# A change to a kernel

A Trainium2 kernel in Tile for eight cores. Each change is traced through the code before it is run; then its result is given, and at the end why.

## The inputs

From the reference program:

~~~python
D_MODEL = 2048
BATCH = 1
SEQ = 512
DEPTH = 1
N_MIXERS = 4
N_HEADS = 16
HEAD_DIM = D_MODEL // N_HEADS
MLA_HEADS = 16
MLA_Q_LORA = 512
MLA_KV_LORA = 512
MLA_NOPE = 128
MLA_ROPE = 64
MLA_V = 128
ROPE_THETA = 10000.0
HGRN_EXPAND = 128
HGRN_HEADS = D_MODEL // HGRN_EXPAND
HGRN_KDIM = HGRN_EXPAND
HGRN_VDIM = D_MODEL // HGRN_HEADS
HGRN_CHUNK = 64
Q_BLOCK = 128
MOBA_BLOCK = 256
MOBA_TOPK = 3
MOBA_Q_CHUNK = 16
D_FF = 4 * D_MODEL
ALPHA = float((2 * DEPTH) ** 0.25)
BETA = float((8 * DEPTH) ** -0.25)
LN_EPS = 1e-5
RMS_EPS = 1e-6
N_MLA_LAYERS = len(range(0, DEPTH, N_MIXERS))
N_HGRN_LAYERS = len(range(1, DEPTH, N_MIXERS))
N_SB_LAYERS = len(range(2, DEPTH, N_MIXERS))
N_MOBA_LAYERS = len(range(3, DEPTH, N_MIXERS))
kernel_name = "hybrid_mla_hgrn2_stickbreak_moba_deepnorm"
F32 = jnp.float32
_drawn_inputs = setup_float32
def setup_float32(seed: int = 0) -> dict:
    key = jax.random.key(0)
    ks = jax.random.split(key, 20)
    def dense(k, shape, fan_in, scale=1.0):
        return jax.random.normal(k, shape, F32) * (scale * fan_in ** -0.5)
    def gain(k, shape):
        return 1.0 + 0.05 * jax.random.normal(k, shape, F32)
    D = D_MODEL
    mla_in_w = MLA_Q_LORA + MLA_KV_LORA + MLA_ROPE
    return {
        "x": jax.random.normal(ks[0], (BATCH, SEQ, D), F32),
        "mla_w_in": dense(ks[1], (N_MLA_LAYERS, D, mla_in_w), D),
        "mla_q_norm": gain(ks[2], (N_MLA_LAYERS, MLA_Q_LORA)),
        "mla_kv_norm": gain(ks[3], (N_MLA_LAYERS, MLA_KV_LORA)),
        "mla_w_uq": dense(ks[4], (N_MLA_LAYERS, MLA_Q_LORA, MLA_HEADS * (MLA_NOPE + MLA_ROPE)), MLA_Q_LORA),
        "mla_w_ukv": dense(ks[5], (N_MLA_LAYERS, MLA_KV_LORA, MLA_HEADS * (MLA_NOPE + MLA_V)), MLA_KV_LORA),
        "mla_w_o": dense(ks[6], (N_MLA_LAYERS, MLA_HEADS * MLA_V, D), MLA_HEADS * MLA_V, BETA),
        "hgrn_w_in": dense(ks[7], (N_HGRN_LAYERS, D, 4 * D), D),
        "hgrn_lb_logits": 0.1 * jax.random.normal(ks[8], (DEPTH, D), F32),
        "hgrn_o_norm": gain(ks[9], (N_HGRN_LAYERS, D)),
        "hgrn_w_o": dense(ks[10], (N_HGRN_LAYERS, D, D), D, BETA),
        "sb_w_in": dense(ks[11], (N_SB_LAYERS, D, 3 * D), D),
        "sb_w_o": dense(ks[12], (N_SB_LAYERS, D, D), D, BETA),
        "moba_w_in": dense(ks[13], (N_MOBA_LAYERS, D, 3 * D), D),
        "moba_w_o": dense(ks[14], (N_MOBA_LAYERS, D, D), D, BETA),
        "ln_g": gain(ks[15], (DEPTH, 2, D)),
        "ln_b": 0.02 * jax.random.normal(ks[16], (DEPTH, 2, D), F32),
        "mlp_w1": dense(ks[17], (DEPTH, D, D_FF), D),
        "mlp_w2": dense(ks[18], (DEPTH, D_FF, D), D_FF, BETA),
    }
def setup_float32(seed=0):
    import zlib
    import numpy as np
    out = dict(_drawn_inputs(seed))
    spreads = {}
    factors = {'mla_q_norm': 8.0, 'mla_kv_norm': 8.0}
    for name, (base, spread) in spreads.items():
        noise = np.random.default_rng([zlib.crc32(name.encode()), seed]).standard_normal(out[name].shape)
        drawn = base * np.exp(spread * noise) if base else spread * noise
        out[name] = __import__('jax').numpy.asarray(drawn.astype(out[name].dtype))
    for name, factor in factors.items():
        out[name] = (out[name] * factor).astype(out[name].dtype)
    return out
def setup_inputs():
    return {k: jnp.asarray(v).astype(jnp.bfloat16) for k, v in setup_float32(0).items()}
~~~

## The kernel

This version passes the check below. Parts that the changes do not touch are left out, as marked.

~~~python
from functools import partial
import ml_dtypes
import numpy as np
import concourse.bass as bass
from concourse import mybir
BF = mybir.dt.bfloat16
F32 = mybir.dt.float32
F16 = mybir.dt.float16
ACT = mybir.ActivationFunctionType
ALU = mybir.AluOpType
AX = mybir.AxisListType
ET = mybir.EngineType
G8 = [list(range(8))]
ALPHA = float(2 ** 0.25)
LN_EPS = 1e-5
RMS_EPS = 1e-6
SCALE = float(192 ** -0.5)
CORES = ("core_a", "core_b", "hbm")
def input_shard_spec():
    return {
        "x": (None, "core_a", None),
        "mla_w_uq": (None, None, CORES),
        "mla_w_ukv": (None, None, CORES),
        "mla_w_o": (None, None, CORES),
        "mlp_w1": (None, None, CORES),
        "mlp_w2": (None, CORES, None),
    }
def rope_tables():
    inv = 1.0 / (10000.0 ** (np.arange(0, 64, 2, dtype=np.float32) / np.float32(64)))
    ang = np.arange(512, dtype=np.float32)[:, None] * inv[None, :].astype(np.float32)
    c, s = np.cos(ang).T, np.sin(ang).T
    return c, s
def kernel(tc, ins, outs):
# ... lines 34 to 41 left out
    ):
        def bank(dt=F32, n=512):
            return pp.tile([128, n], dt, name="bank", tag="bank")
        def sb(shape, dt, name, tag=None):
            return wp.tile(shape, dt, name=name, **({"tag": tag} if tag else {}))
# ... lines 47 to 50 left out
        bf = ml_dtypes.bfloat16
        blk_np = ((pr[:, None] // 8 == pr[None, :] // 8) / 2048.0).astype(np.float32)
        sel8_np = (pr[None, :] % 8 == np.arange(8)[:, None]).astype(bf)
        rc, rs = rope_tables()
        tab_np = np.stack([rc, rs], 1).astype(np.float16)
# ... lines 56 to 61 left out
        nc.vector.memset(ones[:], 1.0)
        ident = sb([128, 128], BF, "ident")
        nc.gpsimd.affine_select(out=ident[:], in_=ones[:], compare_op=ALU.is_equal, fill=0.0, base=0, pattern=[[-1, 128]], channel_multiplier=1)
        permq = sb([128, 128], BF, "permq")
        iv, pv = (a[:].rearrange("p (a s j) -> p a s j", a=2, s=2) for a in (ident, permq))
        mask = sb([128, 128], BF, "mask")
        nc.gpsimd.affine_select(out=mask[:], in_=junk[:, 0:128], compare_op=ALU.is_ge, fill=-1e30, base=0, pattern=[[-1, 128]], channel_multiplier=1)
        xs = [sb([128, 2048], BF, f"x{t}", f"yb{t}") for t in range(2)]
        win = sb([128, 16, 256], BF, "win", "hid")
        wrope = sb([128, 16, 16], BF, "wrope")
        w_in = ins["mla_w_in"][0].rearrange("(k p) c -> p k c", p=128)
        tabd = nc.inline_tensor(tab_np)
        for t in range(2):
            nc.sync.dma_start(out=xs[t][:], in_=x[0, t * 128:(t + 1) * 128, :])
        for i in range(4):
            nc.sync.dma_start(out=win[:, 4 * i:4 * i + 4, :], in_=w_in[:, 4 * i:4 * i + 4, bass.ds(quarter * 256, 256)])
        vec = sb([40, 128], BF, "vec")
        vecO = sb([2, 128], BF, "vecO")
        rows = lambda a: a.rearrange("(k p) -> k p", p=128)
        nc.scalar.dma_start(out=vec[0:4, :], in_=rows(ins["mla_q_norm"][0]))
        nc.scalar.dma_start(out=vec[4:8, :], in_=rows(ins["mla_kv_norm"][0]))
        nc.scalar.dma_start(out=vec[8:24, :], in_=rows(ins["ln_g"][0, 0]))
        nc.scalar.dma_start(out=vec[24:40, :], in_=rows(ins["ln_b"][0, 0]))
        wuq = sb([128, 4, 384], BF, "wuq", "wuq")
        nc.sync.dma_start(out=wuq[:], in_=ins["mla_w_uq"][0].rearrange("(k p) c -> p k c", p=128))
        nc.sync.dma_start(out=wrope[:], in_=w_in[:, :, bass.ds(quarter * 16 + 1024, 16)])
        tab32 = sb([32, 2, 512], F16, "tab32", "obuf")
        nc.sync.dma_start(out=tab32[:], in_=tabd[:])
        ktab = sb([128, 2, 2, 64], F16, "ktab", "rowsT")
        ktabd = nc.inline_tensor(ktab_np)
        nc.sync.dma_start(out=ktab[:], in_=ktabd[:])
        wkv = sb([128, 4, 512], BF, "wkv", "wkv")
        nc.sync.dma_start(out=vecO[:], in_=rows(ins["ln_g"][0, 0])[bass.ds(pid * 2, 2), :])
        def const(shape, dt, name, arr, tag=None):
            t = sb(shape, dt, name, tag)
            d = nc.inline_tensor(arr, name=name + "_d")
            nc.gpsimd.dma_start(out=t[:], in_=d[:])
            return t
        sel8 = const([8, 128], BF, "sel8", sel8_np)
        gbs = sb([8, 4, 256], BF, "gbs")
        for i, n in enumerate(("ln_g", "ln_b")):
            nc.gpsimd.dma_start(out=gbs[:, i::2, :], in_=ins[n][0].rearrange("i (b f) -> b i f", b=8))
        rep = const([32, 2, 128], F16, "rep", rep_np)
        epsr = sb([128, 1], F32, "epsr")
        nc.vector.memset(epsr[:], RMS_EPS)
        epsl = sb([128, 1], F32, "epsl")
        nc.vector.memset(epsl[:], LN_EPS)
        big = sb([128, 4 * 2048], BF, "big")
        ag1 = [big[:, i * 2048:(i + 1) * 2048].bitcast(F16).rearrange("p (r f) -> p r f", r=8) for i in range(2)]
        krw = big[:, 4096:4352].bitcast(F16).rearrange("p (r f) -> p r f", r=8)
        xcT = sb([128, 2, 512], BF, "xcT")
        oT = [[sb([128, 8, 256], BF, f"oT{H}{h}") for h in range(2)] for H in range(2)]
        zTx = [sb([128, 8, 258], BF, f"zT0{c}") for c in range(2)]
        zT = [[a[:, :, 0:256] for a in zTx], [a[:] for a in oT[0]]]
        ob = [zT[t // 2][t % 2] for t in range(4)]
        rq = sb([128, 8, 2], F32, "rq")
        rx = [sb([128, 8, 4], F32, f"rx{H}") for H in range(2)]
        nN = oT[1][0][:, 0:4, :]
        shared = [big[:], xcT[:], rq[:]] + [b[:] for q in oT for b in q] + [a for a in zT[0]] + [b[:] for b in rx]
        wo = sb([128, 16, 256], BF, "wo")
        w1 = sb([128, 16, 1024], BF, "w1")
        w2 = sb([128, 8, 2048], BF, "w2")
        wor = ins["mla_w_o"][0].rearrange("(k p) c -> p k c", p=128)
        w1r = ins["mlp_w1"][0].rearrange("(k p) c -> p k c", p=128)
        w2r = ins["mlp_w2"][0].rearrange("(k p) c -> p k c", p=128)
        with (
            tc.collective(replica_groups=G8, shared_outs=shared, sems=32) as cc,
            tc.manual_schedule(engines={ET.PE, ET.Activation, ET.DVE, ET.Pool, ET.SP}),
        ):
            S = iter(cc.sems)
            def send(dst, src, how, **kw):
                s = next(S)
                inc = cc.remote_dma_broadcast_einops(dst, src, remote_sem=s, **how, **kw)
                return lambda: cc.wait_inc(s, inc, acquire=[dst])
            AG = {"repeat": "R p f -> S p R f"}
            arrive = {}
            def gate(dst, src):
                nc.vector.tensor_copy(dst, src)
            for i in range(2):
                nc.gpsimd.tensor_copy(pv[:, :, i], iv[:, :, 1 - i])
            krz = sb([128, 2, 512], F16, "krz")
            nc.gpsimd.memset(krz[:], 0.0)
            def warm(n):
                b = bank()
                for i in range(n):
                    nc.tensor.matmul(b[:], ones[:, 0:128], junk[:], start=True, stop=True)
            warm(7)
            gbx = sb([128, 4, 256], BF, "gbx")
            def gains2():
                for i in range(2):
                    b = bank()
                    nc.tensor.matmul(b[:], sel8[:], gbs[:, 2 * i:2 * i + 2, :].rearrange("p i f -> p (i f)"), start=True, stop=True)
                    nc.scalar.activation(gbx[:, 2 * i:2 * i + 2, :].rearrange("p i f -> p (i f)"), b[:], ACT.Copy, scale=ALPHA if i == 0 else 1.0)
            xT = sb([128, 16, 256], BF, "xT", "xT2")
            for t in range(2):
                for g in range(2):
                    b = bank(BF, 1024)
                    for i in range(8):
                        nc.tensor.transpose(b[:, i * 128:(i + 1) * 128], xs[t][:, (g * 8 + i) * 128:(g * 8 + i + 1) * 128], ident[:])
                    (nc.vector.tensor_copy if g == 0 else nc.scalar.copy)(
                        xT[:, g * 8:(g + 1) * 8, t * 128:(t + 1) * 128], b[:].rearrange("p (k c) -> p k c", k=8))
            bt = bank(BF, 1024)
            nc.tensor.transpose(bt[:, 0:40], vec[:], ident[0:40, 0:40])
            gv = sb([128, 42], F32, "gv")
            nc.vector.tensor_copy(gv[:, 0:40], bt[:, 0:40])
            for c in range(2):
                nc.vector.tensor_copy(zTx[c][:, :, 256:258].rearrange("p k i -> p i k"), gv[:, 8:40].rearrange("p (i k c) -> p c i k", i=2, c=2)[:, c])
            gains2()
            xo = sb([128, 16, 64], BF, "xo", "xo")
            nc.vector.tensor_copy(xo[:], xT[:, :, bass.ds((pid_dve % 4) * 64, 64)])
            p1 = sb([128, 2, 256], F16, "p1", "p1")
            gown = sb([128, 2], F32, "gown")
            nc.vector.tensor_copy(gown[:], gv[:, bass.ds((pid_dve % 4) * 2, 2)])
            sq = sb([128, 2, 256], BF, "sq", "sq")
            hps = [bank(), bank()]
            def mm1(c, ks):
                for k in ks:
                    nc.tensor.matmul(hps[c][:, 0:256], win[:, k, c * 128:(c + 1) * 128], xT[:, k, :], start=k == 0, stop=k == 15)
            def send_h(c):
                nc.scalar.activation(p1[:, c, :], hps[c][:, 0:256], ACT.Copy, scale=gown[:, c:c + 1])
                arrive["ag1", c] = send(ag1[c], p1[:, c, :], AG)
                nc.scalar.activation(sq[:, c, :], hps[c][:, 0:256], ACT.Square)
            mm1(0, range(0, 8))
            mm1(1, range(0, 4))
# ... lines 186 to 188 left out
            send_h(1)
            b = bank()
            for t in range(2):
                for k in range(16):
                    nc.tensor.matmul(b[:, t * 16:(t + 1) * 16], xT[:, k, t * 128:(t + 1) * 128], wrope[:, k, :], start=k == 0, stop=k == 15)
            krp = sb([128, 32], F16, "krp")
            nc.vector.tensor_copy(krp[:], b[:, 0:32])
            arrive["kr"] = send(krw, krp[:], AG)
            for i in range(2):
                nc.gpsimd.tensor_copy(wkv[:, i, 0:1], junk[:, 0:1])
                nc.sync.dma_start(out=wkv[:, i::2, :], in_=ins["mla_w_ukv"][0].rearrange("(k p) c -> p k c", p=128)[:, i::2, :])
            tab = sb([128, 2, 512], F16, "tab", "tab")
            tb = []
# ... lines 202 to 213 left out
            def load_w1(ch, i):
                sl = (slice(None), slice(8 * i, 8 * i + 8), slice(ch * 512, ch * 512 + 512))
                nc.sync.dma_start(out=w1[sl], in_=w1r[sl])
# ... lines 217 to 233 left out
            def token_scales():
                s8 = tp.tile([128, 4, 2], F32, name="s8")
                nc.vector.tensor_tensor(s8[:], rq[:, 0:8:2, :], rq[:, 1:8:2, :], ALU.add)
                nc.scalar.activation(s8[:], s8[:], ACT.Ln, bias=epsr[:], scale=1.0 / 512)
                nc.scalar.activation(rst[:].rearrange("p a b t -> p (a b) t"), s8[:], ACT.Exp, scale=-0.5)
                nc.vector.tensor_scalar(rsq[:], rst[:, :, 0, :], SCALE, None, ALU.mult)
            banks = {}
            def group(key, lhs, rhs, ks):
                if key not in banks:
                    banks[key] = bank()
                for k in ks:
                    nc.tensor.matmul(banks[key][:, 0:256], lhs(k), rhs(k), start=k == 0, stop=k == 3)
            every = (0, 2, 1, 3)
            def q_nope(H, ks=every):
                for h in range(2):
                    group(("qn", H, h), lambda k: wuq[:, k, h * 192:h * 192 + 128], lambda k: lora(0, k, H), ks)
            def q_nope2(H):
                for h in range(2):
                    nc.scalar.copy(qn[:, h, cols(H)], banks["qn", H, h][:, 0:256])
            def q_rope(H, ks=every):
                group(("qr", H), lambda k: wqr[:, k], lambda k: lora(0, k, H), ks)
            def q_rope2(H):
                b = banks["qr", H]
                t1 = tp.tile([128, 256], F32, name="tq0", bufs=1)
                t2 = tp.tile([128, 256], F16, name="tq1", bufs=1)
                nc.vector.tensor_tensor(t2[:], b[:, 0:256], tab[:, 1, cols(H)], ALU.mult)
                nc.vector.tensor_tensor(t1[:], b[:, 0:256], tab[:, 0, cols(H)], ALU.mult)
                banks["tq", H] = t1, t2
            def q_rope3(H):
                t1, t2 = banks["tq", H]
                b = bank()
                nc.tensor.matmul(b[:, 0:256], permq[:], t2[:], start=True, stop=True)
                nc.vector.tensor_tensor(qr[:, cols(H)], b[:, 0:256], t1[:], ALU.add)
            rks = {}
            dgk = {}
            def k_scale(H, eng):
                for t in range(2):
                    dgk[H, t] = tp.tile([128, 128], F16, name="dgk", bufs=4)
                    eng.tensor_scalar(dgk[H, t][:], ident[:], rst[:, H, 1, t:t + 1], None, ALU.mult)
            def k_scale2(H):
                b = bank()
                for t in range(2):
                    nc.tensor.matmul(b[:, t * 128:(t + 1) * 128], ones[:], dgk[H, t][:], start=True, stop=True)
                rks[H] = tp.tile([128, 256], F32, name="rk")
                nc.scalar.copy(rks[H][:], b[:, 0:256])
            def k_nope(H, ks=every):
                for h in range(2):
                    group(("kn", H, h), lambda k: wkv[:, k, h * 256:h * 256 + 128], lambda k: lora(1, k, H), ks)
            def k_nope2(H):
                for h in range(2):
                    nc.vector.tensor_tensor(kn[:, h, cols(H)], banks["kn", H, h][:, 0:256], rks[H][:], ALU.mult)
            rot = {}
            def k_rope(H, eng):
                raw = krw[:, H * 4:H * 4 + 4, :].rearrange("p q c -> p (q c)")
                if H == 0:
# ... lines 289 to 300 left out
            def k_rope2(H):
                b = bank()
                for t in range(2):
                    nc.tensor.matmul(b[:, t * 128:(t + 1) * 128], rot[H][:, t].rearrange("p h c -> p (h c)"), ident[:], start=True, stop=True)
                for h in range(2):
                    p = slice(h * 64, h * 64 + 64)
                    nc.scalar.copy(krz[p, h, cols(H)], b[p, 0:256])
            def values(H, ts=range(2)):
                for t in ts:
                    b = bank()
                    for k in range(4):
                        nc.tensor.matmul(b[:, 0:256], lora(1, k, H)[:, t * 128:(t + 1) * 128],
                                         wkv[:, k, :].rearrange("p (h s c) -> p s h c", h=2, s=2)[:, 1], start=k == 0, stop=k == 3)
                    nc.scalar.activation(vv[:, H * 2 + t, :], b[:, 0:256], ACT.Copy, scale=rst[:, H, 1, t:t + 1])
# ... lines 315 to 317 left out
            def att1(h, t):
                n = (t + 1) * 128
                H = t // 2
# ... lines 321 to 324 left out
                nm = tp.tile([128, 1], F32, name="nm", bufs=3)
                nc.vector.reduce_max(nm[:], b[:, 0:n], AX.X, negate=True)
                nms = tp.tile([128, 1], F32, name="nms", bufs=3)
                r = rsq[:, H, t % 2:t % 2 + 1]
                nc.vector.tensor_tensor(nms[:], nm[:], r, ALU.mult)
                P = tp.tile([128, 512], F16, name="P", bufs=4)
                l = tp.tile([128, 1], F32, name="l", bufs=4)
                nc.scalar.activation(P[:, 0:n], b[:, 0:n], ACT.Exp, bias=nms[:], scale=r, accum_out=l[:])
                att[h, t] = P, l
            def att_d(h, t):
                P, l = att[h, t]
                rl = tp.tile([128, 1], F32, name="rl", bufs=4)
                nc.vector.reciprocal(rl[:], l[:])
                dg = tp.tile([128, 128], F16, name="dg", bufs=4)
                nc.vector.tensor_scalar(dg[:], ident[:], rl[:], None, ALU.mult)
                att[h, t] = P, dg
            def att2(h, ts, copy):
                b = bank()
                n = 0
                for t in ts:
                    P, dg = att[h, t]
                    for k in range(t + 1):
                        nc.tensor.matmul(b[:, n:n + 128], P[:, k * 128:(k + 1) * 128], dg[:], start=True, stop=True)
                        n += 128
                PT = tp.tile([128, 512], F16, name="PT", bufs=4)
                copy(PT[:, 0:n], b[:, 0:n])
                n = 0
                for t in ts:
                    att[h, t] = PT[:, n:n + (t + 1) * 128]
                    n += (t + 1) * 128
            def att3(h, t):
                PT = att[h, t]
                H = t // 2
                if t % 2 == 0:
                    po[H, h] = bank()
                o = po[H, h][:, (t % 2) * 128:(t % 2) * 128 + 128]
                for k in range(t + 1):
                    nc.tensor.matmul(o, vv[:, k, h * 128:(h + 1) * 128], PT[:, k * 128:(k + 1) * 128], start=k == 0, stop=k == t)
                if t % 2 == 1:
                    nc.scalar.copy(obuf[:, H, h, :], po[H, h][:, 0:256])
                    arrive["o", H, h] = send(oT[H][h][:], obuf[:, H, h, :], AG)
            py = {}
            xg = sb([128, 2, 512], F32, "xg")
            def residual1():
                arrive["xc"]()
                for c in range(2):
                    nc.vector.tensor_scalar(xg[:, c, :], xcT[:, c, :], gv[:, 40 + c:41 + c], ALPHA, ALU.mult, ALU.mult)
            def proj(H, h):
                for c in range(2):
                    if h == 0:
                        py[H, c] = bank()
                    for R in range(8):
                        nc.tensor.matmul(py[H, c][:, 0:256], wo[:, 2 * R + h, c * 128:(c + 1) * 128], oT[H][h][:, R, :],
                                         start=h == 0 and R == 0, stop=h == 1 and R == 7)
# ... lines 379 to 381 left out
            def resid(H):
                cols = slice(H * 256, H * 256 + 256)
                for c in range(2):
                    nc.vector.scalar_tensor_tensor(zg[:, c, cols], py[H, c][:, 0:256], gv[:, 40 + c:41 + c], xg[:, c, cols], ALU.mult, ALU.add)
                    arrive["z", H, c] = send(zT[H][c], zg[:, c, cols], AG)
            def resid2(H):
                cols = slice(H * 256, H * 256 + 256)
                for c in range(2):
                    nc.vector.scalar_tensor_tensor(z[:, c, cols], xcT[:, c, cols], ALPHA, py[H, c][:, 0:256], ALU.mult, ALU.add)
                    nc.scalar.activation(zs[:, c, cols], z[:, c, cols], ACT.Square)
            def stats(H):
                b = bank()
                for t in range(2):
                    m = slice(H * 256 + t * 128, H * 256 + t * 128 + 128)
                    for i, src in enumerate((z, zs)):
                        for c in range(2):
                            nc.tensor.matmul(b[:, t * 2 + i:t * 2 + i + 1], src[:, c, m], ones[:, 0:1], start=c == 0, stop=c == 1)
                nc.vector.tensor_copy(st[:, H, :], b[:, 0:4])
                arrive["st", H] = send(rx[H][:], st[:, H, :], AG)
            mr = sb([128, 2, 2, 4], F32, "mr")
            msB = sb([128, 2, 2, 256], F16, "msB", "tab")
            dgm = sb([128, 2, 2, 128], F16, "dgm", "rowsT")
            def stats2(H):
                arrive["st", H]()
                s4 = tp.tile([128, 2, 2], F32, name="s4")
                nc.vector.tensor_reduce(s4[:].rearrange("p a b -> p (a b)"), rx[H][:].rearrange("p r f -> p f r"), AX.X, ALU.add)
                mean = mr[:, H, :, 0]
                nc.vector.tensor_scalar(mean, s4[:, :, 0], 1.0 / 2048, None, ALU.mult)
                m2 = tp.tile([128, 2], F32, name="m2")
                nc.vector.tensor_tensor(m2[:], mean, mean, ALU.mult)
                var = tp.tile([128, 2], F32, name="var")
                nc.vector.scalar_tensor_tensor(var[:], s4[:, :, 1], 1.0 / 2048, m2[:], ALU.mult, ALU.subtract)
                lv = tp.tile([128, 2], F32, name="lv")
                nc.scalar.activation(lv[:], var[:], ACT.Ln, bias=epsl[:])
                nc.scalar.activation(mr[:, H, :, 3], lv[:], ACT.Exp, scale=0.5)
                nc.scalar.activation(mr[:, H, :, 1], lv[:], ACT.Exp, scale=-0.5)
                nc.scalar.activation(mr[:, H, :, 2], lv[:], ACT.Exp, scale=-1.0)
                for i in range(2):
                    for t in range(2):
                        nc.vector.tensor_scalar(dgm[:, i, t, :], ident[:], mr[:, H, t, 3 * i:3 * i + 1], 2.0 * i - 1.0, ALU.mult, ALU.mult)
            def stats3(H):
                b = bank()
                for i in range(2):
                    for t in range(2):
                        nc.tensor.matmul(b[:, i * 256 + t * 128:i * 256 + t * 128 + 128], ones[:], dgm[:, i, t, :], start=True, stop=True)
                nc.scalar.copy(msB[:, H].rearrange("p i c -> p (i c)"), b[:])
            cs = sb([128, 8, 2], F32, "cs")
            hid = sb([128, 8, 512], BF, "hid", "hid")
            pm = {}
            def up(H, g, c, Rs=range(8), hook=None):
                fs = range(4 * g, 4 * g + 4)
                n = 258 if H == 0 else 256
                src = zTx[c] if H == 0 else zT[1][c]
                if c == 0:
                    if Rs[0] == 0:
                        for f in fs:
                            pm[H, f] = bank()
                    for R in Rs:
                        for f in fs:
                            nc.tensor.matmul(pm[H, f][:, 0:n], w1[:, 2 * R, f * 128:(f + 1) * 128], src[:, R, :], start=R == 0, stop=False)
                    return
                for f in fs:
                    for R in range(8):
                        nc.tensor.matmul(pm[H, f][:, 0:n], w1[:, 2 * R + 1, f * 128:(f + 1) * 128], src[:, R, :], start=False, stop=R == 7)
                    if H == 0:
                        nc.vector.tensor_copy(cs[:, f, :], pm[H, f][:, 256:258])
                    if hook and f < fs[2]:
                        continue
                    if hook and f == fs[2]:
                        hook()
                        finish(H, f - 2)
                        finish(H, f - 1)
                    finish(H, f)
            def finish(H, f):
                t1 = tp.tile([128, 256], F32, name="t1")
                nc.vector.scalar_tensor_tensor(t1[:], msB[:, H, 0, :], cs[:, f, 0:1], pm[H, f][:, 0:256], ALU.mult, ALU.add)
                t2 = tp.tile([128, 256], BF, name="t2")
                nc.vector.scalar_tensor_tensor(t2[:], msB[:, H, 1, :], cs[:, f, 1:2], t1[:], ALU.mult, ALU.add)
                rl = tp.tile([128, 256], BF, name="relu", bufs=2)
                nc.scalar.activation(rl[:], t2[:], ACT.Relu)
                nc.gpsimd.tensor_tensor(hid[:, f, H * 256:H * 256 + 256], rl[:], rl[:], ALU.mult)
            def normed(H):
                for t in range(2):
                    b = bank(BF, 1024)
                    for c in range(2):
                        nc.tensor.transpose(b[:, c * 128:(c + 1) * 128], z[:, c, H * 256 + t * 128:H * 256 + t * 128 + 128], ident[:])
                    nc.vector.tensor_scalar(nn[:, H * 2 + t, :], b[:, 0:256], mr[:, H, t, 0:1], mr[:, H, t, 1:2], ALU.subtract, ALU.mult)
            ah = sb([128, 4, 256], BF, "ah", "xo")
            def residual2():
                w = send(nN, nn, {"rearrange": "R (S j) t f -> S (j R) t f"})
                w()
                bc = lambda i: gbx[:, i:i + 1, :].to_broadcast([128, 4, 256])
                nc.vector.tensor_tensor(ah[:], nN, bc(0), ALU.mult)
                nc.vector.tensor_tensor(ah[:], ah[:], bc(1), ALU.add)
            ybs = {}
            rbh = [[big[:, t * 2048 + hf * 1024:t * 2048 + hf * 1024 + 1024].rearrange("p (r f) -> p r f", r=8) for hf in range(2)] for t in range(4)]
            rbq = [rbh[3][1].rearrange("p r f -> p (r f)")[:, i * 512:(i + 1) * 512].rearrange("p (r f) -> p r f", r=8) for i in range(2)]
            w2v = w2[:].rearrange("p k (b s f) -> p k s b f", b=8, s=2)
            w2q = w2[:].rearrange("p k (b s q f) -> p k s q b f", b=8, s=2, q=2)
            def down(t, after={}):
                yb = sb([128, 2, 1024], BF, f"yb{t}", ("yb0", "yb1", "xT2")[t % 3])
                s = mr[:, t // 2, t % 2, 2:3]
                how = {"rearrange": "R (S j) (b f) -> S (j b) R f"}
                for c in range(4):
                    hf, bh = c // 2, c % 2
                    fine = t == 3 and hf == 1
                    if fine and bh == 1:
                        for i, (lo, n) in enumerate(((0, 4), (4, 2), (6, 2))):
                            b = bank()
                            for f in range(8):
                                nc.tensor.matmul(b[:, 0:n * 64], hid[:, f, t * 128:(t + 1) * 128], w2q[:, f, 1, 1, lo:lo + n, :], start=f == 0, stop=f == 7)
                            o = yb[:, 1, 512 + lo * 64:512 + lo * 64 + n * 64]
                            if i == 1:
                                nc.vector.tensor_scalar(o, b[:, 0:n * 64], s, None, ALU.mult)
                            else:
                                nc.scalar.activation(o, b[:, 0:n * 64], ACT.Copy, scale=s)
                    else:
                        b = bank()
                        for f in range(8):
                            for g in after.get((c, f), ()):
                                g()
                            w = w2q[:, f, 1, 0] if fine else w2v[:, f, hf, bh * 4:bh * 4 + 4, :]
                            nc.tensor.matmul(b[:], hid[:, f, t * 128:(t + 1) * 128], w, start=f == 0, stop=f == 7)
                        o = yb[:, hf, bh * 512:(bh + 1) * 512]
                        if c % 2 == 0 and not fine:
                            nc.vector.tensor_scalar(o, b[:], s, None, ALU.mult)
                        else:
                            nc.scalar.activation(o, b[:], ACT.Copy, scale=s)
                    if fine:
                        arrive["y", t, 1 + bh] = send(rbq[bh], yb[:, 1, bh * 512:(bh + 1) * 512], how, sizes={"b": 8})
                    elif bh == 1:
                        arrive["y", t, hf] = send(rbh[t][hf], yb[:, hf, :], how, sizes={"b": 8})
            fin = {}
            sqj = sb([128, 128], BF, "sqj")
            def norm2a(t, i):
                arrive["y", t, i]()
                if i == 0:
                    fin[t] = tp.tile([128, 256], F32, name="z2"), tp.tile([128, 3, 2], F32, name="s6")
                z2, s6 = fin[t]
                if t == 3:
                    n = slice(0, 128) if i == 0 else slice(64 + i * 64, 128 + i * 64)
                    m = 128 if i == 0 else 64
                    b = bank()
                    src = rbh[3][0] if i == 0 else rbq[i - 1]
                    for R in range(8):
                        nc.tensor.matmul(b[:, 0:m], ident[:], src[:, R, :], start=R == 0, stop=False)
                    nc.tensor.matmul(b[:, 0:m], ident[:], ah[:, t, n], start=False, stop=True)
                    nc.vector.tensor_scalar(z2[:, n], b[:, 0:m], 0.0, None, ALU.add, ALU.add, accum_out=s6[:, i, 0:1])
                    nc.vector.scalar_tensor_tensor(sqj[:, 0:m], z2[:, n], 1.0, z2[:, n], ALU.mult, ALU.mult, accum_out=s6[:, i, 1:2])
                else:
                    n = slice(i * 128, i * 128 + 128)
                    nc.vector.tensor_reduce(z2[:, n], rbh[t][i].rearrange("p r f -> p f r"), AX.X, ALU.add)
                    nc.vector.scalar_tensor_tensor(z2[:, n], ah[:, t, n], 1.0, z2[:, n], ALU.mult, ALU.add, accum_out=s6[:, i, 0:1])
                    nc.scalar.activation(sqj[:], z2[:, n], ACT.Square, accum_out=s6[:, i, 1:2])
            def norm2b(t):
                z2, s6 = fin[t]
                ms = bank()
                m = 3 if t == 3 else 2
                for i in range(m):
                    nc.tensor.matmul(ms[:, 0:2], blk[:], s6[:, i, :], start=i == 0, stop=i == m - 1)
                nv = tp.tile([128, 1], F32, name="nv")
                nc.vector.tensor_scalar(nv[:], ms[:, 0:1], ms[:, 0:1], ms[:, 1:2], ALU.mult, ALU.subtract)
                lv = tp.tile([128, 1], F32, name="lv2")
                nc.scalar.activation(lv[:], nv[:], ACT.Ln, bias=epsl[:], scale=-1.0)
                nc.vector.scalar_tensor_tensor(z2[:], z2[:], ms[:, 0:1], gbx[:, 2, :], ALU.subtract, ALU.mult)
                rstd = tp.tile([128, 1], F32, name="rstd")
                nc.scalar.activation(rstd[:], lv[:], ACT.Exp, scale=-0.5)
                of = tp.tile([128, 256], BF, name="of")
                nc.vector.scalar_tensor_tensor(of[:], z2[:], rstd[:], gbx[:, 3, :], ALU.mult, ALU.add)
                if t < 3:
                    arrive["out", t] = send(ob[t], of[:], AG)
                else:
                    for i in range(4):
                        p = slice(i * 32, i * 32 + 32)
                        arrive["out", t, i] = send(ob[t][p], of[p], AG)
            def store(t):
                dst = out[0, t * 128:(t + 1) * 128, :].rearrange("(r j) (b f) -> (j b) r f", r=8, b=8)
                if t < 3:
                    arrive["out", t]()
                    nc.sync.dma_start(out=dst, in_=ob[t])
                else:
                    for i in range(4):
                        p = slice(i * 32, i * 32 + 32)
                        arrive["out", t, i]()
                        nc.sync.dma_start(out=dst[p], in_=ob[t][p])
            A = [(0, 0), (0, 1), (1, 0), (1, 1)]
            B = [(0, 2), (1, 2), (0, 3), (1, 3)]
            act, dve = nc.scalar.copy, nc.vector.tensor_copy
            even, odd = (0, 2), (1, 3)
            arrive["ag1", 0]()
            q_nope(0, even)
            q_rope(0, even)
            arrive["kr"]()
            k_rope(0, nc.gpsimd)
            arrive["ssq"]()
            token_scales()
            k_scale(0, nc.vector)
            arrive["ag1", 1]()
            q_rope(0, odd)
            q_nope(0, odd)
            k_scale2(0)
            k_nope(0, even)
            q_rope2(0)
            q_rope3(0)
            k_rope2(0)
            k_nope(0, odd)
            q_nope2(0)
            k_nope2(0)
            arrive["xc"] = send(xcT[:], xo[:], {"rearrange": "R p (S c) m -> S p c (R m)"})
            nc.gpsimd.tensor_copy(w1[:, 0, 0:1], junk[:, 0:1])
            load_w1(0, 0)
            k_rope(1, nc.gpsimd)
            k_scale(1, nc.gpsimd)
            blk = const([128, 128], F32, "blk", blk_np)
            values(0, (0,))
            att1(*A[0])
            att1(*A[1])
            att1(*A[2])
            att1(*A[3])
            values(0, (1,))
            k_scale2(1)
            k_rope2(1)
            q_rope(1)
            att_d(*A[0])
            att_d(*A[1])
            q_rope2(1)
            att_d(*A[2])
            att_d(*A[3])
            q_nope(1)
            q_rope3(1)
            att2(0, (0, 1), act)
            att2(1, (0, 1), dve)
            k_nope(1)
            q_nope2(1)
            k_nope2(1)
            for a in A:
                att3(*a)
            gate(w1[:, 8, 0:1], obuf[:, 0, 1, 0:1])
            load_w1(0, 1)
            residual1()
            for a in B:
                att1(*a)
            values(1, (0,))
            arrive["o", 0, 0]()
            proj(0, 0)
            arrive["o", 0, 1]()
            proj(0, 1)
            att_d(*B[0])
# ... lines 630 to 640 left out
            resid2(0)
            arrive["z", 0, 0]()
            up(0, 0, 0, range(0, 3))
            att3(*B[0])
# ... lines 645 to 651 left out
            stats2(0)
            arrive["z", 0, 1]()
            up(0, 0, 1, hook=partial(stats3, 0))
            arrive["o", 1, 0]()
            arrive["o", 1, 1]()
            proj(1, 0)
            proj(1, 1)
# ... lines 659 to 663 left out
            for i in range(4):
                nc.sync.dma_start(out=w2[:, 2 * i:2 * i + 2, :], in_=w2r[:, 2 * i:2 * i + 2, :])
            up(0, 1, 0, range(5, 8))
            stats2(1)
            up(0, 1, 1, hook=partial(stats3, 1))
            arrive["z", 1, 0]()
            up(1, 0, 0)
            normed(0)
            normed(1)
            residual2()
            arrive["z", 1, 1]()
            up(1, 0, 1)
            up(1, 1, 0)
            up(1, 1, 1)
            down(0)
            for t in range(3):
                down(t + 1, {(0, 4): (partial(norm2a, t, 0),), (1, 2): (partial(norm2a, t, 1),), (2, 4): (partial(norm2b, t), partial(store, t))})
            norm2a(3, 0)
            norm2a(3, 1)
            norm2a(3, 2)
            norm2b(3)
            store(3)
~~~

## The check

Each version is built for the chip and then run in the instruction-level simulator with its race detector on. The run must end, and the outputs must be finite and agree with the reference within bounds. A version can fail by a data race, a semaphore race, a deadlock, NaN or inf, wrong values, a read of memory that it has not written, or a refusal by the build. The simulator fills memory that was never written with NaN and refuses most reads of bytes that still belong to an earlier tile. Tile gives a tile its slot at its first write; tiles of one tag take their slots in the order in which the code first writes them, while other ready work may be reordered; a deadlock over slots is found when the kernel is built.

## Change 1, to the kernel above

~~~diff
--- before.py
+++ after.py
@@ -116,7 +116,8 @@
         ob = [zT[t // 2][t % 2] for t in range(4)]
         rq = sb([128, 8, 2], F32, "rq")
         rx = [sb([128, 8, 4], F32, f"rx{H}") for H in range(2)]
-        nN = oT[1][0][:, 0:4, :]
+        nN = oT[1][0][:, 0:3, :]
+        nN3 = oT[1][0][0:64, 4:6, :]
         shared = [big[:], xcT[:], rq[:]] + [b[:] for q in oT for b in q] + [a for a in zT[0]] + [b[:] for b in rx]
         wo = sb([128, 16, 256], BF, "wo")
         w1 = sb([128, 16, 1024], BF, "w1")
@@ -125,7 +126,7 @@
         w1r = ins["mlp_w1"][0].rearrange("(k p) c -> p k c", p=128)
         w2r = ins["mlp_w2"][0].rearrange("(k p) c -> p k c", p=128)
         with (
-            tc.collective(replica_groups=G8, shared_outs=shared, sems=32) as cc,
+            tc.collective(replica_groups=G8, shared_outs=shared, sems=40) as cc,
             tc.manual_schedule(engines={ET.PE, ET.Activation, ET.DVE, ET.Pool, ET.SP}),
         ):
             S = iter(cc.sems)
@@ -466,104 +467,125 @@
                     for c in range(2):
                         nc.tensor.transpose(b[:, c * 128:(c + 1) * 128], z[:, c, H * 256 + t * 128:H * 256 + t * 128 + 128], ident[:])
                     nc.vector.tensor_scalar(nn[:, H * 2 + t, :], b[:, 0:256], mr[:, H, t, 0:1], mr[:, H, t, 1:2], ALU.subtract, ALU.mult)
-            ah = sb([128, 4, 256], BF, "ah", "xo")
+            ah = sb([128, 3, 256], BF, "ah", "xo")
+            ah3 = sb([64, 2, 256], BF, "ah3")
             def residual2():
-                w = send(nN, nn, {"rearrange": "R (S j) t f -> S (j R) t f"})
-                w()
-                bc = lambda i: gbx[:, i:i + 1, :].to_broadcast([128, 4, 256])
-                nc.vector.tensor_tensor(ah[:], nN, bc(0), ALU.mult)
-                nc.vector.tensor_tensor(ah[:], ah[:], bc(1), ALU.add)
+                ws = [send(nN, nn[:, 0:3, :], {"rearrange": "R (S j) t f -> S (j R) t f"})]
+                for u in range(2):
+                    ws.append(send(nN3[:, u], nn[u * 64:u * 64 + 64, 3, :], {"rearrange": "R (S j) f -> S (j R) f"}))
+                for w in ws:
+                    w()
+                for dst, src, n in ((ah[:], nN, 3), (ah3[:], nN3, 2)):
+                    bc = lambda i: gbx[0:dst.shape[0], i:i + 1, :].to_broadcast([dst.shape[0], n, 256])
+                    nc.vector.tensor_tensor(dst, src, bc(0), ALU.mult)
+                    nc.vector.tensor_tensor(dst, dst, bc(1), ALU.add)
             ybs = {}
             rbh = [[big[:, t * 2048 + hf * 1024:t * 2048 + hf * 1024 + 1024].rearrange("p (r f) -> p r f", r=8) for hf in range(2)] for t in range(4)]
-            rbq = [rbh[3][1].rearrange("p r f -> p (r f)")[:, i * 512:(i + 1) * 512].rearrange("p (r f) -> p r f", r=8) for i in range(2)]
             w2v = w2[:].rearrange("p k (b s f) -> p k s b f", b=8, s=2)
             w2q = w2[:].rearrange("p k (b s q f) -> p k s q b f", b=8, s=2, q=2)
+            def evac(o, b, scale, eng):
+                if eng is nc.scalar:
+                    eng.activation(o, b, ACT.Copy, scale=scale)
+                else:
+                    eng.tensor_scalar(o, b, scale, None, ALU.mult)
             def down(t, after={}):
                 yb = sb([128, 2, 1024], BF, f"yb{t}", ("yb0", "yb1", "xT2")[t % 3])
                 s = mr[:, t // 2, t % 2, 2:3]
-                how = {"rearrange": "R (S j) (b f) -> S (j b) R f"}
                 for c in range(4):
                     hf, bh = c // 2, c % 2
-                    fine = t == 3 and hf == 1
-                    if fine and bh == 1:
-                        for i, (lo, n) in enumerate(((0, 4), (4, 2), (6, 2))):
-                            b = bank()
-                            for f in range(8):
-                                nc.tensor.matmul(b[:, 0:n * 64], hid[:, f, t * 128:(t + 1) * 128], w2q[:, f, 1, 1, lo:lo + n, :], start=f == 0, stop=f == 7)
-                            o = yb[:, 1, 512 + lo * 64:512 + lo * 64 + n * 64]
-                            if i == 1:
-                                nc.vector.tensor_scalar(o, b[:, 0:n * 64], s, None, ALU.mult)
-                            else:
-                                nc.scalar.activation(o, b[:, 0:n * 64], ACT.Copy, scale=s)
-                    else:
+                    b = bank()
+                    for f in range(8):
+                        for g in after.get((c, f), ()):
+                            g()
+                        nc.tensor.matmul(b[:], hid[:, f, t * 128:(t + 1) * 128], w2v[:, f, hf, bh * 4:bh * 4 + 4, :], start=f == 0, stop=f == 7)
+                    evac(yb[:, hf, bh * 512:(bh + 1) * 512], b[:], s, nc.scalar if bh else nc.vector)
+                    if bh == 1:
+                        arrive["y", t, hf] = send(rbh[t][hf], yb[:, hf, :], {"rearrange": "R (S j) (b f) -> S (j b) R f"}, sizes={"b": 8})
+            rs3 = sb([128, 2], F32, "rs3")
+            rb3 = [[big[0:64, 6144 + q * 1024:7168 + q * 1024].rearrange("p (r h f) -> p r h f", r=8, h=2) for q in range(2)],
+                   [oT[1][1][0:64, 4 * q:4 * q + 4, :].rearrange("p a f -> p (a f)").rearrange("p (r h f) -> p r h f", r=8, h=2) for q in range(2)]]
+            def scales3():
+                for u in range(2):
+                    for h in range(2):
+                        nc.vector.tensor_copy(rs3[h * 64:h * 64 + 64, u:u + 1], mr[u * 64:u * 64 + 64, 1, 1, 2:3])
+            def down3(after={}):
+                yb = sb([128, 2, 2, 512], BF, "yb3", "yb0")
+                for c in range(4):
+                    u, q = c // 2, c % 2
+                    lo = 0
+                    for i, n in enumerate((4, 2, 2) if c == 3 else (8,)):
                         b = bank()
                         for f in range(8):
-                            for g in after.get((c, f), ()):
-                                g()
-                            w = w2q[:, f, 1, 0] if fine else w2v[:, f, hf, bh * 4:bh * 4 + 4, :]
-                            nc.tensor.matmul(b[:], hid[:, f, t * 128:(t + 1) * 128], w, start=f == 0, stop=f == 7)
-                        o = yb[:, hf, bh * 512:(bh + 1) * 512]
-                        if c % 2 == 0 and not fine:
-                            nc.vector.tensor_scalar(o, b[:], s, None, ALU.mult)
-                        else:
-                            nc.scalar.activation(o, b[:], ACT.Copy, scale=s)
-                    if fine:
-                        arrive["y", t, 1 + bh] = send(rbq[bh], yb[:, 1, bh * 512:(bh + 1) * 512], how, sizes={"b": 8})
-                    elif bh == 1:
-                        arrive["y", t, hf] = send(rbh[t][hf], yb[:, hf, :], how, sizes={"b": 8})
+                            if i == 0:
+                                for g in after.get((c, f), ()):
+                                    g()
+                            for h in range(2):
+                                nc.tensor.matmul(b[h * 64:h * 64 + 64, 0:n * 64], hid[:, f, 384 + u * 64:448 + u * 64], w2q[:, f, h, q, lo:lo + n, :], start=f == 0, stop=f == 7)
+                        evac(yb[:, u, q, lo * 64:(lo + n) * 64], b[:, 0:n * 64], rs3[:, u:u + 1], nc.vector if i == 1 or c in (0, 2) else nc.scalar)
+                        lo += n
+                    ws = [send(rb3[u][q][:, :, h, :], yb[h * 64:h * 64 + 64, u, q, :], {"rearrange": "R (S j) (b f) -> S (j b) R f"}, sizes={"b": 8}) for h in range(2)]
+                    arrive["y3", u, q] = lambda ws=ws: [w() for w in ws]
             fin = {}
-            sqj = sb([128, 128], BF, "sqj")
+            sqj = sb([128, 128], BF, "sqj", "p1")
             def norm2a(t, i):
                 arrive["y", t, i]()
                 if i == 0:
                     fin[t] = tp.tile([128, 256], F32, name="z2"), tp.tile([128, 3, 2], F32, name="s6")
                 z2, s6 = fin[t]
-                if t == 3:
-                    n = slice(0, 128) if i == 0 else slice(64 + i * 64, 128 + i * 64)
-                    m = 128 if i == 0 else 64
+                n = slice(i * 128, i * 128 + 128)
+                nc.vector.tensor_reduce(z2[:, n], rbh[t][i].rearrange("p r f -> p f r"), AX.X, ALU.add)
+                nc.vector.scalar_tensor_tensor(z2[:, n], ah[:, t, n], 1.0, z2[:, n], ALU.mult, ALU.add, accum_out=s6[:, i, 0:1])
+                nc.scalar.activation(sqj[:], z2[:, n], ACT.Square, accum_out=s6[:, i, 1:2])
+                if i == 1:
+                    nc.vector.tensor_tensor(s6[:, 2, :], s6[:, 0, :], s6[:, 1, :], ALU.add)
+            def norm3a(u, q):
+                arrive["y3", u, q]()
+                if q == 0:
+                    fin[3 + u] = tp.tile([128, 256], F32, name="z2"), tp.tile([128, 3, 2], F32, name="s6")
+                z2, s6 = fin[3 + u]
+                piece = lambda a: a.rearrange("p (h q f) -> p h q f", h=2, q=2)[:, :, q, :]
+                zq, aq = piece(z2[0:64, :]), piece(ah3[:, u, :])
+                sj = sqj[0:64, :].rearrange("p (h f) -> p h f", h=2)
+                if u == 0:
+                    nc.vector.tensor_reduce(zq, rb3[u][q].rearrange("p r h f -> p h f r"), AX.X, ALU.add)
+                    nc.vector.scalar_tensor_tensor(zq, aq, 1.0, zq, ALU.mult, ALU.add, accum_out=s6[0:64, q, 0:1])
+                else:
                     b = bank()
-                    src = rbh[3][0] if i == 0 else rbq[i - 1]
+                    bq = b[0:64, 0:128]
                     for R in range(8):
-                        nc.tensor.matmul(b[:, 0:m], ident[:], src[:, R, :], start=R == 0, stop=False)
-                    nc.tensor.matmul(b[:, 0:m], ident[:], ah[:, t, n], start=False, stop=True)
-                    nc.vector.tensor_scalar(z2[:, n], b[:, 0:m], 0.0, None, ALU.add, ALU.add, accum_out=s6[:, i, 0:1])
-                    nc.vector.scalar_tensor_tensor(sqj[:, 0:m], z2[:, n], 1.0, z2[:, n], ALU.mult, ALU.mult, accum_out=s6[:, i, 1:2])
-                else:
-                    n = slice(i * 128, i * 128 + 128)
-                    nc.vector.tensor_reduce(z2[:, n], rbh[t][i].rearrange("p r f -> p f r"), AX.X, ALU.add)
-                    nc.vector.scalar_tensor_tensor(z2[:, n], ah[:, t, n], 1.0, z2[:, n], ALU.mult, ALU.add, accum_out=s6[:, i, 0:1])
-                    nc.scalar.activation(sqj[:], z2[:, n], ACT.Square, accum_out=s6[:, i, 1:2])
+                        nc.tensor.matmul(bq, ident[0:64, 0:64], rb3[u][q][:, R].rearrange("p h f -> p (h f)"), start=R == 0, stop=False)
+                    nc.tensor.matmul(bq, ident[0:64, 0:64], aq, start=False, stop=True)
+                    nc.vector.tensor_scalar(zq, bq.rearrange("p (h f) -> p h f", h=2), 0.0, None, ALU.add, ALU.add, accum_out=s6[0:64, q, 0:1])
+                nc.vector.scalar_tensor_tensor(sj, zq, 1.0, zq, ALU.mult, ALU.mult, accum_out=s6[0:64, q, 1:2])
             def norm2b(t):
                 z2, s6 = fin[t]
-                ms = bank()
-                m = 3 if t == 3 else 2
-                for i in range(m):
-                    nc.tensor.matmul(ms[:, 0:2], blk[:], s6[:, i, :], start=i == 0, stop=i == m - 1)
-                nv = tp.tile([128, 1], F32, name="nv")
-                nc.vector.tensor_scalar(nv[:], ms[:, 0:1], ms[:, 0:1], ms[:, 1:2], ALU.mult, ALU.subtract)
-                lv = tp.tile([128, 1], F32, name="lv2")
-                nc.scalar.activation(lv[:], nv[:], ACT.Ln, bias=epsl[:], scale=-1.0)
-                nc.vector.scalar_tensor_tensor(z2[:], z2[:], ms[:, 0:1], gbx[:, 2, :], ALU.subtract, ALU.mult)
-                rstd = tp.tile([128, 1], F32, name="rstd")
-                nc.scalar.activation(rstd[:], lv[:], ACT.Exp, scale=-0.5)
+                p = slice(0, 128) if t < 3 else slice(0, 64)
+                ms = bank()[p]
+                for i in ((2,) if t < 3 else (0, 1)):
+                    nc.tensor.matmul(ms[:, 0:2], blk[p, p], s6[p, i, :], start=i != 1, stop=i != 0)
+                nv = tp.tile([128, 1], F32, name="nv")[p]
+                nc.vector.tensor_scalar(nv, ms[:, 0:1], ms[:, 0:1], ms[:, 1:2], ALU.mult, ALU.subtract)
+                lv = tp.tile([128, 1], F32, name="lv2")[p]
+                nc.scalar.activation(lv, nv, ACT.Ln, bias=epsl[p], scale=-1.0)
+                nc.vector.scalar_tensor_tensor(z2[p], z2[p], ms[:, 0:1], gbx[p, 2, :], ALU.subtract, ALU.mult)
+                rstd = tp.tile([128, 1], F32, name="rstd")[p]
+                nc.scalar.activation(rstd, lv, ACT.Exp, scale=-0.5)
                 of = tp.tile([128, 256], BF, name="of")
-                nc.vector.scalar_tensor_tensor(of[:], z2[:], rstd[:], gbx[:, 3, :], ALU.mult, ALU.add)
+                nc.vector.scalar_tensor_tensor(of[p], z2[p], rstd, gbx[p, 3, :], ALU.mult, ALU.add)
+                for i, (p, d) in enumerate(pieces(t)):
+                    arrive["out", t, i] = send(d, of[p], AG)
+            def pieces(t):
                 if t < 3:
-                    arrive["out", t] = send(ob[t], of[:], AG)
-                else:
-                    for i in range(4):
-                        p = slice(i * 32, i * 32 + 32)
-                        arrive["out", t, i] = send(ob[t][p], of[p], AG)
+                    return [(slice(0, 128), ob[t])]
+                if t == 3:
+                    return [(slice(0, 64), ob[3][0:64])]
+                return [(slice(i * 32, i * 32 + 32), oT[0][0][i * 32:i * 32 + 32]) for i in range(2)]
             def store(t):
-                dst = out[0, t * 128:(t + 1) * 128, :].rearrange("(r j) (b f) -> (j b) r f", r=8, b=8)
-                if t < 3:
-                    arrive["out", t]()
-                    nc.sync.dma_start(out=dst, in_=ob[t])
-                else:
-                    for i in range(4):
-                        p = slice(i * 32, i * 32 + 32)
-                        arrive["out", t, i]()
-                        nc.sync.dma_start(out=dst[p], in_=ob[t][p])
+                lo, n = (t * 128, 128) if t < 3 else (384 + (t - 3) * 64, 64)
+                dst = out[0, lo:lo + n, :].rearrange("(r j) (b f) -> (j b) r f", r=8, b=8)
+                for i, (p, d) in enumerate(pieces(t)):
+                    arrive["out", t, i]()
+                    nc.sync.dma_start(out=dst[p], in_=d)
             A = [(0, 0), (0, 1), (1, 0), (1, 1)]
             B = [(0, 2), (1, 2), (0, 3), (1, 3)]
             act, dve = nc.scalar.copy, nc.vector.tensor_copy
@@ -610,8 +632,8 @@
             q_nope(1)
             q_rope3(1)
             att2(0, (0, 1), act)
+            k_nope(1)
             att2(1, (0, 1), dve)
-            k_nope(1)
             q_nope2(1)
             k_nope2(1)
             for a in A:
@@ -676,10 +698,16 @@
             up(1, 1, 0)
             up(1, 1, 1)
             down(0)
-            for t in range(3):
-                down(t + 1, {(0, 4): (partial(norm2a, t, 0),), (1, 2): (partial(norm2a, t, 1),), (2, 4): (partial(norm2b, t), partial(store, t))})
-            norm2a(3, 0)
-            norm2a(3, 1)
-            norm2a(3, 2)
-            norm2b(3)
-            store(3)
+            hooks = lambda t: {(0, 4): (partial(norm2a, t, 0),), (1, 2): (partial(norm2a, t, 1),), (2, 4): (partial(norm2b, t), partial(store, t))}
+            for t in range(2):
+                down(t + 1, hooks(t))
+            scales3()
+            h3 = hooks(2)
+            h3[2, 6] = (partial(norm3a, 0, 0),)
+            h3[3, 1] = (partial(norm3a, 0, 1),)
+            h3[3, 6] = (partial(norm2b, 3), partial(store, 3))
+            down3(h3)
+            norm3a(1, 0)
+            norm3a(1, 1)
+            norm2b(4)
+            store(4)
~~~

### Trace

1. The hunks, in the diff's order.
 - `nN` shrinks to `oT[1][0][:, 0:3, :]`. `nN3 = oT[1][0][0:64, 4:6, :]` is new.
 - `sems` goes from 32 to 40.
 - `ah` becomes [128,3,256] in tag "xo". `ah3` [64,2,256] is new. `residual2` makes three sends.
 - `down` loses its fine path. `rbq` is gone. `evac`, `rs3`, `rb3` (in `big` and `oT[1][1]`), `scales3` and `down3` (yb3, tag "yb0") are new.
 - `sqj` moves to tag "p1". `norm2a` adds a sum into `s6[:, 2, :]`. `norm3a` is new.
 - `norm2b` works on a partition slice. `pieces` and `store` handle t = 0..4, and t = 4 lands in `oT[0][0]`.
 - `k_nope(1)` moves ahead of `att2(1, ...)`.
 - The tail is re-hooked.

2. Semaphores. Is 40 enough for `next(S)`? The old sends are ag1 2, kr 1, ssq 1 (its send is in left-out lines, but `arrive["ssq"]` exists), xc 1, o 4, z 4, st 2, nn 1, y 9 and out 7, which total 32, the old constant. The new ones keep the first 16 (2+1+1+1+4+4+2 = 15, plus nn, was 16, so 15 without it) and add nn 3, y 6, y3 4×2 = 8 and out 3+1+2 = 6. That gives 15+3+6+8+6 = 38, below 40. Each send has its own semaphore and its own closure, and `ws=ws` binds early in the lambda.

3. `residual2`. For u=1 the source is `nn[64:128, 3, :]`, with S=8 and j=8, sent to partition j*8+R of `nN3[:, 1]`, 64 rows. `bc` reads `dst` and `n` inside the loop that calls it, so late binding does no harm. `gbx` is a function of p%8, so rows 0..63 carry the right blocks. Is `oT[1][0]` free on every receiver? `proj(1,0)` reads it before the z sends of H=1 and the statistics that `normed(1)` uses via `stats2(1)`. A sender holding `st`,1 from all cores therefore follows every core's `proj(1, 0)`. This is ordered.

4. `down3` arithmetic. `w2q` is "p k (b s q f)" with 8·2·2·64 = 2048.
 - First trip c=0: u=0, q=0, n=8. The matmuls write `b[0:64, 0:512]` and `b[64:128, 0:512]`, one bank, with lhsT of 64 columns, tokens 384..447.
 - Middle trip c=2: u=1, q=0, tokens 448..511.
 - Last trip c=3: n = 4, 2, 2 with lo = 0, 4, 6, covering 512 columns.
 Two accumulation groups are open at once in the bank. Does one `start` clear the other? The Trainium skill's PSUM page says the clear covers the bank times the quadrants written. Here these are quadrants 0-1 and 2-3, so the groups stay independent.

5. Scale and evacuation. `rs3[h*64+i, u]` takes `mr[u*64+i, 1, 1, 2]`, the reciprocal variance of token 384+u*64+i, and row h*64+i of the bank holds that token. `scales3` writes all four pieces before `down3`. `evac` gives an SBUF scalar and an SBUF output, legal on both engines.

6. Reception of y3. The send for h carries 64 rows of [(b f)] = 8×64 into `rb3[u][q][:, :, h, :]`, which is [64,8,64]. `rb3[0][q]` spans big columns 6144..8191, the old t=3 region. `rb3[1][q]` is `oT[1][1][0:64, 4q:4q+4]`, 1024 values. Could a sender overwrite `oT[1][1]` before a receiver's `proj(1, 1)` has read it? The sender waits for z(1,1) before `up(1, 0, 1)`, whose results feed `hid`. Every core's z(1,1) follows its `proj(1,1)` matmuls. This closes.

7. `norm3a` and `norm2b`. `piece` maps (h q f) to columns h*128+q*64+f, matching s, q, f of `w2q`. For u=1 the identity is [64,64] and the group runs start at R=0 and stop at `aq`. In `norm2b`, t<3 uses i=2 with start and stop both true, and `s6[:,2,:]` was written in `norm2a(t,1)`. For t≥3, i=0 starts and i=1 stops. Only rows 0..63 of `s6`, `z2` and `of` are read, and those are the written ones. `blk[0:64,0:64]` keeps whole 8×8 blocks. No unwritten byte is read.

8. Tags and banks. `sqj` (256 bytes) fits in `p1` (1024 bytes), whose last reader is `k_rope2(1)`, long before. `z2`/`s6` for index 3 are taken at hook (2,6), after `norm2b(2)` at (2,4). Index 4 comes after `norm2b(3)` at (3,6). Moving `k_nope(1)` changes the ring: the eight banks before `att2(1)` are then kn×2, att2(0), q_rope3, qn×2, q_rope and k_rope2. The eighth is drained by the copies in `k_rope2`, issued earlier. The pool's declaration is left out, but with eight banks no cycle appears. Space grows by about 0.8 KiB, so no sum is formed.

9. Output buffers. `zT[1]` is `[a[:] for a in oT[0]]`, and `ob = [zT[t // 2][t % 2] for t in range(4)]`. So `ob[2]` is `oT[0][0]` and `ob[3]` is `oT[0][1]`. `pieces(4)` returns `oT[0][0][i * 32:i * 32 + 32]`, the lower 64 partitions of `ob[2]`. In the old code no two outputs shared a buffer.

10. What orders the two uses? Take receiver Y and sender X. On Y, `store(2)` waits for `arrive["out", 2, 0]` and issues `nc.sync.dma_start(out=dst[p], in_=d)`, reading all of `oT[0][0]`. X's `norm2b(4)` writes `oT[0][0][0:64]` of every core, Y included. X gets there after `norm3a(1, 1)`, so after Y's y3(1,1) arrived. Y's y3(1,1) needs Y's matmuls of c=3, the evacuation and the send. None of those lines waits for completion of Y's `store(2)`.

11. Could some other edge close it? X's own tracking can make X's send wait for X's `store(2)`, but that says nothing about Y's. Y's `norm2b(3)`, `store(3)` and `arrive["out", 3, 0]` touch `oT[0][1]`. If the sends issue on the same queue as the store, program order would put y3(1,1) after the store's issue. The Trainium skill's DMA page says, however, that only the completion semaphore orders dependent DMAs, and that nothing orders DMAs across the 16 engines. No line sends a completion of `store(2)` to the other cores.

12. The write side has the same gap. Core Z's out-2 write into Y and X's out-4 write into Y hit the same rows. X's send depends on Z's y3(1,1), and neither depends on Z's out-2 landing at Y. `arrive["out", 2, 0]` on Y waits for it only for Y's own store.

13. Weighing. Semaphore count, shapes, PSUM groups, scales and first reads all close. The unclosed place is `oT[0][0][0:64]`: a remote write for t=4 against another core's DMA read in `store(2)`. In time the store has several microseconds of slack, so values would likely be right; a detector working on order would still see it. The remaining doubt is whether the collective's unseen internals add a cross-core edge. The forecast is a data race on `oT[0][0]`.

Verdict before the run: it fails with a data race (chance of passing: 30 in 100).

### Result

The version failed with a data race.

~~~text
concourse.bass_interp.WorkerRaceCondition: Worker process crashed during simulation: 1 (exit code 1), 2 (exit code 1), 3 (exit code 1), 4 (exit code 1), 5 (exit code 1), 6 (exit code 1), 7 (exit code 1), 8 (exit code 1)
Worker 1 raised bass_rust.RaceCondition: Multi-core race on oT00_159: prior op issued by core 0, current op issued by core 4 (detected on core 0)
WRITE(oT00_159) without proper synchronization with prior op READ(oT00_159) that updates DMAHW5_88 to 64, but this WRITE only waited on DMAHW5_88 >= 48. The prior op is SDMA packets on HWDGE queue of SP (qSPDynamicHW) engines 0,1,2,3,4,5,6,7,8,9,10,11,12,13,14,15 (#25 on engine 0).
Prior Instruction I-1561 :  SP DMACopy wait:S[PE_88]>=563 out=[dt.bfloat16@out_set+524288:[[256, 128], [32768, 8], [1, 256]]] in=[dt.bfloat16@oT00_159_set:[[2048, 128], [256, 8], [1, 256]]] queue=qSPDynamicHW mode=Copy oob_is_err=True cce_op=AluOpType.bypass single_packet=False ant_dge_precooked=True  update:S[DMAHW5_88]+=16 layer=timed_kernel
Current Instruction I-1698 :  PL RemoteDMABroadcastHostgenTriggerAnt wait:S[DVE_88]>=198 out=[dt.bfloat16@oT00_159_set:[[2048, 32], [1, 2048]]] in=[dt.bfloat16@of_1696_set:[[256, 32], [1, 256]]] contiguous_bytes=512 remote_sem=137 remote_sem_name=collective_36_88 local_sem_update=SyncUpdate(sync_type='semaphore', id=162, ant_name='DMAHOSTGEN1_88', update_mode='sem-add-imm', update_value=16, update_reg=None) src_stride_d=0 src_stride_i=262144 src_stride_j=0 dst_stride_s=512 dst_stride_i=262144 dst_stride_j=0 dim_i=32 dim_j=1 dst_shared=False cce=0 cce_dtype=0 replica_group_size=8 port_peer_only [cut]
Prior Instruction Traceback:
File "kernel.py", line 709, in kernel
down3(h3)
File "kernel.py", line 521, in down3
g()
File "kernel.py", line 588, in store
nc.sync.dma_start(out=dst[p], in_=d)
~~~

## Trying a fix

Steps 9 to 12 found this fault: I-1561 is core 0's `store(2)` reading `oT00_159`, I-1698 is core 4's first t = 4 send, and DMAHW5_88 reaches 64 against a wait for 48. The t = 4 rows need a landing buffer already free on every core.

~~~diff
--- before.py
+++ after.py
@@ -580,5 +580,5 @@
                 if t == 3:
                     return [(slice(0, 64), ob[3][0:64])]
-                return [(slice(i * 32, i * 32 + 32), oT[0][0][i * 32:i * 32 + 32]) for i in range(2)]
+                return [(slice(i * 32, i * 32 + 32), oT[1][0][i * 32:i * 32 + 32]) for i in range(2)]
             def store(t):
                 lo, n = (t * 128, 128) if t < 3 else (384 + (t - 3) * 64, 64)
~~~

`oT[1][0]` is last read by the vector engine in `residual2`, after all three arrivals. Each core's y3(1,1) send waits for a later vector evacuation, and `norm2b(4)` needs those sends, so the t = 4 writes follow every read. No space or semaphore is added, and `store(4)` is the only later reader. The doubt is wrong values in the new 64-row path, which the race kept from being compared. Chance of passing: 86 in 100.

The patched version passed the check.

The patch cures the race: the t = 4 rows leave `oT[0][0]`, and the output check passes, which settles the forecast's doubt about the 64-row path; it was not run on a chip. No part of the change is given up, and no wait is added. The cause's "Steps 9 to 12" takes in too much: steps 9 to 11 hold, but step 12's second overlap is false for two different senders, as they fill separate slots.

## Why change 1 failed

The deciding rule is the DMA page's: a DMA that depends on an earlier DMA is ordered by the earlier one's completion semaphore, not by sharing its queue or engine. The message applies it across cores. Before the change each output tile had a buffer of its own, so no later broadcast met `store(2)`.

On a chip the early store has the rest of `down3` and the last norm in which to finish, so harm is not shown (not run) and only the checker objects.

The trace in hindsight. The forecast before the run was right. Steps 9 to 11 decided it: the shared buffer, then the missing edge from `store(2)` on one core to another core's t = 4 send.

Step 12 is false where the two senders differ, and the verdict does not rest on it. It claims a second overlap, between core Z's out-2 write and core X's out-4 write into Y. `AG` is `"R p f -> S p R f"`, so each sender R fills its own slot `[:, R, :]` of 256 values; the writes of two different senders share partitions but no bytes. The store is different, since it reads all eight slots and so meets core 4's write.

Recounted: 32 old sends and 38 new; space growth of 1024 + 32 - 256 = 800 bytes; eight banks before `att2(1)`. Step 8 rests on the left-out pool declaration, step 2 on the left-out ssq send, and step 13's slack of microseconds is a guess. The failing run settles step 13's doubt: no unseen cross-core edge covers this store. In the patched version the readers in `residual2` do have such an edge, through each core's y3(1,1) data.

To carry over. When a change lands a later broadcast in a buffer that every core is still storing to DRAM, look for a chain from the completion of each receiver's store to the sender; data that the core sent after it issued the store is such a chain only if its send waited for the store's completion.
